# A change to a kernel

A Trainium2 kernel in Tile for eight cores. Each change is traced through the code before it is run; then its result is given, and at the end why.

## The inputs

From the reference program:

~~~python
D_MODEL = 1024
BATCH = 1
SEQ = 2048
DEPTH = 1
SSM_WIDTH = D_MODEL // 2
SSM_GROUP = 16
SSM_GROUPS = SSM_WIDTH // SSM_GROUP
SSM_STATE = 64
SB_HEAD_DIM = 64
SB_WIDTH = D_MODEL // 2
SB_HEADS = SB_WIDTH // SB_HEAD_DIM
MIX_WIDTH = SSM_WIDTH + SB_WIDTH
IN_WIDTH = SSM_WIDTH + 3 * SB_WIDTH
Q_BLOCK = 128
MEM_LEN = 256
XA_HEADS = 4
XA_HEAD_DIM = 128
XA_WIDTH = XA_HEADS * XA_HEAD_DIM
D_FF = 4 * D_MODEL
NORM_EPS = 1e-6
DT_MIN = 1e-3
DT_MAX = 1e-1
kernel_name = "hymba_s5_stickbreaking_block"
~~~

The reference program's inputs, by name, type and shape, before any split over the cores:

~~~text
x: bfloat16 [1, 2048, 1024]
mem: bfloat16 [1, 256, 1024]
g_mix: bfloat16 [1, 1024]
w_in: bfloat16 [1, 1024, 2048]
ssm_a_re: bfloat16 [1, 32, 64]
ssm_a_im: bfloat16 [1, 32, 64]
ssm_log_dt: bfloat16 [1, 32]
ssm_b_re: bfloat16 [1, 32, 64, 16]
ssm_b_im: bfloat16 [1, 32, 64, 16]
ssm_c_re: bfloat16 [1, 32, 16, 64]
ssm_c_im: bfloat16 [1, 32, 16, 64]
ssm_d: bfloat16 [1, 512]
ssm_w_glu: bfloat16 [1, 512, 512]
sb_g_q: bfloat16 [1, 64]
sb_g_k: bfloat16 [1, 64]
g_out_ssm: bfloat16 [1, 512]
g_out_sb: bfloat16 [1, 512]
w_out: bfloat16 [1, 1024, 1024]
g_xa: bfloat16 [1, 1024]
g_mem: bfloat16 [1, 1024]
xa_w_q: bfloat16 [1, 1024, 512]
xa_w_kv: bfloat16 [1, 1024, 1024]
xa_g_q: bfloat16 [1, 128]
xa_g_k: bfloat16 [1, 128]
xa_w_o: bfloat16 [1, 512, 1024]
g_mlp: bfloat16 [1, 1024]
w_up: bfloat16 [1, 1024, 4096]
w_down: bfloat16 [1, 4096, 1024]
~~~

## The kernel

This version passes the check below. Parts that the changes do not touch are left out, as marked.

~~~python
import numpy as np
import ml_dtypes
import concourse.bass as bass
from concourse import mybir
F32 = mybir.dt.float32
F16 = mybir.dt.float16
I32 = mybir.dt.int32
BF16 = mybir.dt.bfloat16
AF = mybir.ActivationFunctionType
OP = mybir.AluOpType
AX = mybir.AxisListType
P = 128
R = 8
GROUPS = [list(range(8))]
EPS = 1e-6
BSCALE = 32.0
MAGIC = 12582912.0
NRING = 19
TWO_PI = 6.283185307179586
def input_shard_spec():
    eight = ("core_a", "core_b", "hbm")
    return {
        "ssm_a_re": (None, eight, None),
        "ssm_a_im": (None, eight, None),
        "ssm_log_dt": (None, eight),
        "ssm_b_re": (None, eight, None, None),
        "ssm_b_im": (None, eight, None, None),
        "ssm_c_re": (None, eight, None, None),
        "ssm_c_im": (None, eight, None, None),
        "ssm_d": (None, eight),
    }
def bc(ap, n):
    return ap.unsqueeze(2).broadcast_to([ap.shape[0], ap.shape[1], n])
def kernel(tc, ins, outs):
    nc = tc.nc
    out = outs[0]
    V, A, G, T, S = nc.vector, nc.scalar, nc.gpsimd, nc.tensor, nc.sync
# ... lines 38 to 40 left out
    with es:
        sb = es.enter_context(tc.tile_pool(name="sb", bufs=1))
        wk = es.enter_context(tc.tile_pool(name="wk", bufs=2))
        ps = es.enter_context(tc.tile_pool(name="ps", bufs=2, space=bass.MemoryType.PSUM))
        es.enter_context(tc.manual_schedule())
        def big(name):
            return ps.tile([P, 2, 512], F32, name=name, tag="big", bufs=2)
        def ring(name):
            return sb.tile([P, 4096], BF16, name=name, tag="ring", bufs=NRING)
        def k2(name, shape=(P, 1024), dt=F16):
            return wk.tile(list(shape), dt, name=name, tag="k2", bufs=3)
        def k1(name, shape=(P, 512), dt=F16):
            return wk.tile(list(shape), dt, name=name, tag="k1", bufs=2)
        def bank(name, tag="s", dt=F32):
            return ps.tile([P, 512 if dt == F32 else 1024], dt, name=name, tag=tag, bufs=2)
# ... lines 56 to 61 left out
        NP_ = 17
        NPH = NP_ + 256
# ... lines 64 to 66 left out
        kidx_d = nc.inline_tensor(np.concatenate([np.tile(ks, (P, 1)), sgn], axis=1).astype(np.float32), "kidx")
        x_sb = [sb.tile([P, 1024], BF16, name=f"x{t}") for t in range(2)]
        for t in range(2):
            S.dma_start(x_sb[t][:], ins["x"][0, bass.ds(pid * P + 1024 * t, P), :])
        kc = sb.tile([P, 4 * P], BF16, name="kc")
        small = sb.tile([P, 2048], BF16, name="small", tag="y2")
        npos = [0]
        def tiny(rows, dt=BF16):
            npos[0] += P
            v = small[0:rows, npos[0] - P:npos[0]]
            return v if dt == BF16 else v.bitcast(dt)
        s5 = sb.tile([P, 2048], F32, name="s5", tag="x2t")
        pos = [0]
        def carve(shape, dt=F32):
            n = int(np.prod(shape))
            w = n if dt == F32 else (n + 1) // 2
            v = s5[:, pos[0]:pos[0] + w]
            pos[0] += w
            if dt != F32:
                v = v.bitcast(dt)[:, 0:n]
            if len(shape) == 2:
                v = v.rearrange("p (a b) -> p a b", a=shape[0])
            elif len(shape) == 3:
                v = v.rearrange("p (a b c) -> p a b c", a=shape[0], b=shape[1])
            return v
        gm, gst, gqs = tiny(8), tiny(26), tiny(2)
        ast, dsk, gso = tiny(8), tiny(1), tiny(8)
# ... lines 94 to 96 left out
        b_sb = carve([2, 4, 16], BF16)
        cst = carve([P], BF16)[0:64]
# ... lines 99 to 113 left out
        ident = kc[:, 0:P].bitcast(F16)
# ... lines 115 to 117 left out
        ORDER = (1, 0, 2, 3)
# ... lines 119 to 126 left out
        send1 = ring("send1")[:].bitcast(F16).rearrange("p (r t a i) -> p r t a i", r=8, t=2, a=2)
        memt = sb.tile([P, 2, 1024], BF16, name="memt", tag="yT")
# ... lines 129 to 137 left out
        spr = [ring(f"sp{i}")[:] for i in range(4)]
        ring_sp0 = spr[0]
        spb = [v.rearrange("p (u n) -> p u n", u=8) for v in spr]
        mg = sb.tile([P, 4096], BF16, name="mg", tag="mg")
# ... lines 142 to 146 left out
        def wo_src(c, hf):
            return ins["w_out"][0, 512 * hf:512 * hf + 512, c * 512:(c + 1) * 512].rearrange("(r p) n -> p r n", p=64)
# ... lines 149 to 156 left out
        tin = sb.tile([P, 16], F32, name="tin")
# ... lines 158 to 161 left out
        mhalf = sb.tile([P, 4], F32, name="mhalf")
        G.memset(mhalf[:], -0.5)
        def rpow(dst, src, scale, n, pool=True, scr=None, eps=EPS):
# ... lines 165 to 168 left out
            if scr is None:
                scr = [wk.tile([P, 4], F32, name=nm, tag=nm, bufs=1) for nm in ("nms", "nt")]
# ... lines 171 to 177 left out
        def sumsq(xt, h, ss, on_act):
            if on_act:
                A.activation(h, xt, AF.Square, accum_out=ss)
            else:
                V.tensor_tensor_reduce(h, xt, xt, 1.0, 0.0, OP.mult, OP.add, ss)
        def trans(h, name, gains, dst, tag):
            pt = ps.tile([P, 1024], F16, name="pt_" + name, tag=tag, bufs=2)
            for q in range(2):
                for k in range(4 * q, 4 * q + 4):
                    T.transpose(pt[:, k * P:(k + 1) * P], h[:, k * P:(k + 1) * P], ident)
                V.tensor_tensor(dst[:, 4 * q:4 * q + 4], pt[:, 512 * q:512 * q + 512].rearrange("p (k t) -> p k t", k=4),
                                bc(gains[:, 4 * q:4 * q + 4], P), OP.mult)
        def norm_T(xt, name, gains, dst, rs, tag="s"):
            h = k2("h")
            ss = wk.tile([P, 1], F32, name="ss", tag="ss", bufs=2)
            sumsq(xt, h[:], ss[:], True)
            rpow(rs, ss[:], 1.0 / 1024, 1)
            V.tensor_scalar(h[:], xt, rs, None, OP.mult)
            yield
            trans(h, name, gains, dst, tag)
            yield
        def scaled_T(t, name, gains, dst):
            h, junk = k2("h"), k2("junk")
            V.tensor_scalar(h[:], x2[t], rx[:, t:t + 1], None, OP.mult)
            ss = wk.tile([P, 1], F32, name="ss", tag="ss", bufs=2)
            A.activation(junk[:], x2[t], AF.Square, accum_out=ss[:])
            trans(h, name, gains, dst, "big")
            V.tensor_scalar(ss[:], ss[:], 1.0 / 1024, EPS, OP.mult, OP.add)
            return ss
        def run(*gens):
            gens = list(gens)
            while gens:
                for g_ in list(gens):
                    try:
                        next(g_)
                    except StopIteration:
                        gens.remove(g_)
        def take(g_, n):
            for _ in range(n):
                try:
                    next(g_)
                except StopIteration:
                    return
        def run2(main, n, other):
            for _ in other:
                take(main, n)
            for _ in main:
                pass
        def par(*gens):
            gens = list(gens)
            while gens:
                for g_ in list(gens):
                    try:
                        next(g_)
                    except StopIteration:
                        gens.remove(g_)
                yield
        def chain(*gens):
            for g_ in gens:
                yield from g_
        gm16, gq16, af = tiny(8, F16), tiny(2, F16), k1("af", (8, P), F32)[:]
        i32 = carve([8])[0:8]
        V.tensor_copy(gm16, gm)
        ptg0 = bank("ptg0", dt=F16, tag="o")
        T.transpose(ptg0[:, 0:8], gm16, ident[0:8, 0:8])
        gmT = sb.tile([P, 8], F32, name="gmT")
        V.tensor_copy(gmT[:], ptg0[:, 0:8])
        V.tensor_copy(i32, ident[0:8, 0:8])
        V.tensor_copy(gq16, gqs)
        V.tensor_copy(af, ast)
        hT = [sb.tile([P, 8, P], F16, name=f"hT{t}", tag=f"hT{t}") for t in range(2)]
        run(*[norm_T(x_sb[t][:], f"a{t}", gmT[:], hT[t][:], rx[:, t:t + 1]) for t in range(2)])
        V.tensor_tensor(rx2, rx, rx, OP.mult)
        V.tensor_scalar(ep2, rx2, EPS, None, OP.mult)
        pta = bank("pta", tag="o")
        T.transpose(pta[:, 0:8], af, i32)
        ptq0 = bank("ptq0", dt=F16, tag="o")
        T.transpose(ptq0[:, 0:2], gq16, ident[0:2, 0:2])
        gqk = sb.tile([P, 2], F32, name="gqk")
        lam, dt_, ld, rd = carve([2, 4]), carve([4]), carve([2, 4]), carve([4])
        mag = carve([4, NP_])
        ssc = carve([2, 4 * NP_]).rearrange("p a (g k) -> p a g k", g=4)
        ap_ = carve([2, 4 * NP_]).rearrange("p a (g k) -> p a g k", g=4)
        sxf = sxr[:].bitcast(F32)
        BAz = sxr[:, 0:2048].bitcast(F16).rearrange("p (g s n) -> p g s n", g=4, s=8)
        u1, u2 = (sxf[:, 1024 + 512 * i:1536 + 512 * i].rearrange("p (g s c) -> p g s c", g=4, s=8) for i in range(2))
        bb, bA = carve([2, 4, 16]), carve([2, 4, 16])
        t4 = carve([4, 16])
        sm = carve([6, 4])
        phf = ring_sp0.bitcast(F32)
        pf, pr_ = (phf[:, 1024 * i:1024 * i + 1024].rearrange("p (g c) -> p g c", g=4) for i in range(2))
        sinr, cosr = tab[:, 0], tab[:, 1]
        def pw(a, i, lo, n):
            return ap_[:, i, :, lo:lo + n].unsqueeze(3).broadcast_to([P, 4, n, 16])
        def rep(v, n):
            return v.unsqueeze(2).broadcast_to([P, 4, n, 16])
        def kb_(lo, n):
            return kidx[:, lo:lo + n].unsqueeze(1).broadcast_to([P, 4, n])
        def frac(f_, r_, lo, n):
            V.tensor_tensor(f_, kb_(lo, n), bc(ld[:, 1], n), OP.mult)
            V.tensor_scalar(r_, f_, MAGIC, MAGIC, OP.add, OP.subtract)
            V.tensor_tensor(f_, f_, r_, OP.subtract)
        def cosine(tc_):
            G.tensor_tensor(tc_, tc_, tc_, OP.mult)
            G.tensor_scalar(tc_, tc_, -2.0, 1.0, OP.mult, OP.add)
        G.memset(BAz, 0.0)
        c16t = carve([2, P], F16)[0:64]
        cf = spr[1].bitcast(F32)
        v1, v2 = (cf[:, 512 * i:512 * i + 512].rearrange("p (g s c) -> p g s c", g=4, s=8) for i in range(2))
        cA = cf[:, 1024:1152].rearrange("p (i g c) -> p i g c", i=2, g=4)
        t4c = cf[:, 1152:1216].rearrange("p (g c) -> p g c", g=4)
        CA = cf[:, 1280:1536].bitcast(F16).rearrange("p (g s c) -> p g s c", g=4, s=8)
        Bz = cf[:, 1536:1792].bitcast(F16).rearrange("p (g n) -> p g n", g=4)
        CAz = misc[:, 0:2048].bitcast(F16).rearrange("p (g s n) -> p g s n", g=4, s=8)
        G.memset(CAz, 0.0)
        G.memset(Bz, 0.0)
        def prep():
            V.tensor_copy(lam, pta[:, 0:8].rearrange("p (a g) -> p a g", a=2))
            A.activation(dt_, ldt, AF.Exp)
            V.tensor_tensor(ld, lam, dt_.unsqueeze(1).broadcast_to([P, 2, 4]), OP.mult)
            V.tensor_scalar(ld[:, 1], ld[:, 1], 1.0 / TWO_PI, None, OP.mult)
            V.tensor_tensor(mag, kb_(0, NP_), bc(ld[:, 0], NP_), OP.mult)
            V.tensor_scalar(rd, ld[:, 1], MAGIC, MAGIC, OP.add, OP.subtract)
            A.activation(mag, mag, AF.Exp)
            V.tensor_tensor(ld[:, 1], ld[:, 1], rd, OP.subtract)
            sfr = k1("sfr", (P, 2, 4, NP_), F32)
            frac(sfr[:, 0], sfr[:, 1], 0, NP_)
            A.activation(ssc[:, 0], sfr[:, 0], AF.Sin, scale=TWO_PI * (1 - 1e-7))
            A.activation(ssc[:, 1], sfr[:, 0], AF.Sin, scale=TWO_PI / 2)
            cosine(ssc[:, 1])
            V.tensor_copy(c16t[:, 0, 0:64], cst[:, 0:64])
            V.tensor_scalar(c16t[:, 0, 64:128], cst[:, 64:128], -1.0, None, OP.mult)
            V.tensor_scalar(c16t[:, 1, 0:64], cst[:, 64:128], -1.0, None, OP.mult)
            V.tensor_scalar(c16t[:, 1, 64:128], cst[:, 0:64], -1.0, None, OP.mult)
            V.tensor_copy(b_sb[64:128], b_sb[0:64])
            V.tensor_copy(gqk[:], ptq0[:, 0:2])
            V.tensor_tensor(gqk[:, 0:1], gqk[:, 0:1], gqk[:, 1:2], OP.mult)
            V.tensor_scalar(gqk[:, 0:1], gqk[:, 0:1], 64 ** -0.5, None, OP.mult)
            yield
            frac(pf, pr_, NP_, 256)
            A.activation(sinr, pf, AF.Sin, scale=kidx[:, NPH:NPH + 1])
            A.activation(cosr, pf, AF.Sin, scale=TWO_PI / 2)
            cosine(cosr)
            V.tensor_tensor(ap_[:, 0], mag, ssc[:, 1], OP.mult)
            V.tensor_tensor(ap_[:, 1], mag, ssc[:, 0], OP.mult)
            ptc = bank("ptc", dt=F16, tag="o")
            for i in range(2):
                T.transpose(ptc[:, i * 64:(i + 1) * 64], c16t[:, i], ident[0:64, 0:64])
            V.tensor_scalar(cA, ptc[:, 0:128].rearrange("p (i g c) -> p i g c", i=2, g=4),
                            1.0 / BSCALE, None, OP.mult)
            G.tensor_tensor(v1, rep(cA[:, 0], 8), pw(ap_, 0, 1, 8), OP.mult)
            G.tensor_tensor(v2, rep(cA[:, 1], 8), pw(ap_, 1, 1, 8), OP.mult)
            for g in range(4):
                G.tensor_tensor(CAz[:, g, :, 16 * g:16 * g + 16], v1[:, g], v2[:, g], OP.add)
            G.tensor_tensor(CA[:, :, 0, :], cA[:, 0], bc(ap_[:, 0, :, 0], 16), OP.mult)
            G.tensor_tensor(t4c, cA[:, 1], bc(ap_[:, 1, :, 0], 16), OP.mult)
            G.tensor_tensor(CA[:, :, 0, :], CA[:, :, 0, :], t4c, OP.add)
            G.tensor_tensor(CA[:, :, 1:8, :], v1[:, :, 0:7], v2[:, :, 0:7], OP.add)
            yield
            V.tensor_scalar(sm[:, 0], ap_[:, 0, :, 1], -1.0, None, OP.add)
            ai1 = ap_[:, 1, :, 1]
            V.tensor_tensor(sm[:, 1], lam[:, 0], lam[:, 0], OP.mult)
            V.tensor_tensor(sm[:, 2], lam[:, 1], lam[:, 1], OP.mult)
            V.tensor_tensor(sm[:, 1], sm[:, 1], sm[:, 2], OP.add)
            V.reciprocal(sm[:, 1], sm[:, 1])
            V.tensor_scalar(sm[:, 1], sm[:, 1], BSCALE, None, OP.mult)
            V.tensor_tensor(sm[:, 2], sm[:, 0], lam[:, 0], OP.mult)
            V.tensor_tensor(sm[:, 3], ai1, lam[:, 1], OP.mult)
            V.tensor_tensor(sm[:, 2], sm[:, 2], sm[:, 3], OP.add)
            V.tensor_tensor(sm[:, 4], sm[:, 2], sm[:, 1], OP.mult)
            V.tensor_tensor(sm[:, 2], ai1, lam[:, 0], OP.mult)
            V.tensor_tensor(sm[:, 3], sm[:, 0], lam[:, 1], OP.mult)
            V.tensor_tensor(sm[:, 2], sm[:, 2], sm[:, 3], OP.subtract)
            V.tensor_tensor(sm[:, 5], sm[:, 2], sm[:, 1], OP.mult)
            V.tensor_tensor(bb[:, 0], b_sb[:, 0], bc(sm[:, 4], 16), OP.mult)
            V.tensor_tensor(t4, b_sb[:, 1], bc(sm[:, 5], 16), OP.mult)
            V.tensor_tensor(bb[:, 0], bb[:, 0], t4, OP.subtract)
            V.tensor_tensor(bb[:, 1], b_sb[:, 1], bc(sm[:, 4], 16), OP.mult)
            V.tensor_tensor(t4, b_sb[:, 0], bc(sm[:, 5], 16), OP.mult)
            V.tensor_tensor(bb[:, 1], bb[:, 1], t4, OP.add)
            V.tensor_copy(bA[0:64, 0], bb[0:64, 0])
            V.tensor_scalar(bA[0:64, 1], bb[0:64, 1], -1.0, None, OP.mult)
            V.tensor_copy(bA[64:128, 0], bb[64:128, 1])
            V.tensor_copy(bA[64:128, 1], bb[64:128, 0])
            yield
            V.tensor_tensor(u1, rep(bA[:, 0], 8), pw(ap_, 0, 9, 8), OP.mult)
            V.tensor_tensor(u2, rep(bA[:, 1], 8), pw(ap_, 1, 9, 8), OP.mult)
            for g in range(4):
                V.tensor_tensor(BAz[:, g, :, 16 * g:16 * g + 16], u1[:, g], u2[:, g], OP.add)
            yield
        SLOT = {1: 0, 2: 2, 3: 3, 0: 1}
        def send_blocks(ab):
            for t in range(2):
                pt = bank("ptx", dt=F16)
                for h in range(8):
                    T.transpose(pt[:, h * P:(h + 1) * P],
                                pnt[:, t, h, 2 * ab:2 * ab + 2, :].rearrange("p a d -> p (a d)"), ident)
                pv = pt[:].rearrange("p (h t) -> p h t", h=8)
                if ab == 1:
                    V.tensor_scalar(send1[0:64, :, t, 1], pv[0:64], gqk[0:64, 0:1], None, OP.mult)
                    A.copy(send1[64:128, :, t, 1], pv[64:128])
                else:
                    A.copy(send1[0:64, :, t, 0], pv[0:64])
                    V.tensor_copy(send1[64:128, :, t, 0, :].rearrange("p h (s c) -> p h c s", s=8),
                                  pv[64:128].rearrange("p h (c s) -> p h c s", s=8))
        prp = prep()
        def proj(j):
            if j == 0:
                pj = [bank(f"pj0{t}", tag="o")[:] for t in range(2)]
            else:
                pjb = big(f"pj{j}")
                pj = [pjb[:, t] for t in range(2)]
            for t in range(2):
                for k in range(8):
                    T.matmul(pj[t], lhsT=hT[t][:, k], rhs=w_in[j][:, k], start=(k == 0), stop=(k == 7))
            src = [v.rearrange("p (h d) -> p h d", h=8) for v in pj]
            dst = pnt[:, :, :, SLOT[j], :]
            if j in (1, 2):
                s8 = wk.tile([P, 16], F32, name="s8", tag="s8", bufs=2)
                for t in range(2):
                    sq = k2("sq", (P, 8, 64), F32)
                    A.activation(sq[:], src[t], AF.Square)
                    V.tensor_reduce(s8[:, 8 * t:8 * t + 8], sq[:], AX.X, OP.add)
                rpow(s8[:], s8[:], 1.0 / 64, 16, False, scr16)
                yield
                for t in range(2):
                    V.tensor_tensor(dst[:, t], src[t], bc(s8[:, 8 * t:8 * t + 8], 64), OP.mult)
            else:
                A.copy(dst[:, 0], src[0])
                V.tensor_copy(dst[:, 1], src[1])
            yield
        q_, u_, k_, v_ = (proj(j) for j in ORDER)
        take(prp, 1)
        take(q_, 1)
        take(u_, 1)
        take(prp, 1)
        take(q_, 1)
        take(k_, 1)
        send_blocks(0)
        take(prp, 1)
        g16 = tiny(26, F16)
        V.tensor_copy(g16, gst)
        ptg = bank("ptg", dt=F16, tag="o")
        T.transpose(ptg[:, 0:26], g16, ident[0:26, 0:26])
        gT = sb.tile([P, 26], F32, name="gT")
        V.tensor_copy(gT[:], ptg[:, 0:26])
        V.tensor_tensor(gqk[:, 1:2], gT[:, 24:25], gT[:, 25:26], OP.mult)
        V.tensor_scalar(gqk[:, 1:2], gqk[:, 1:2], 128 ** -0.5, None, OP.mult)
        memT = [sb.tile([P, 8, P], F16, name=f"memT{t}", tag=f"hT{t}") for t in range(2)]
        mrs = wk.tile([P, 2], F32, name="mrs", tag="rs", bufs=2)
        mg_ = [norm_T(memt[:, t], f"m{t}", gT[:, 8:16], memT[t][:], mrs[:, t:t + 1]) for t in range(2)]
        for g_ in mg_:
            take(g_, 1)
        take(v_, 1)
        take(k_, 1)
        send_blocks(1)
        run(prp)
        for g_ in mg_:
            take(g_, 1)
        r1 = sb.tile([P, R, 2, 2, P], F16, name="r1", tag="r1")
        with tc.collective(replica_groups=GROUPS, shared_outs=[r1[:]], sems=1) as cc:
            (recv,) = cc.sems
            inc = cc.remote_dma_broadcast_einops(
                r1[:].rearrange("p r t a i -> p r (t a i)"),
                send1[:].rearrange("p r t a i -> p r (t a i)"),
                remote_sem=recv, rearrange="R p S f -> S p R f")
            cc.wait_inc(recv, inc, acquire=[r1[:]])
        go16 = tiny(8, F16)
        V.tensor_copy(go16, gso)
        ptg3 = bank("ptg3", dt=F16, tag="o")
        T.transpose(ptg3[:, 0:8], go16, ident[0:8, 0:8])
        goT = sb.tile([P, 8], F32, name="goT")
        V.tensor_scalar(goT[0:64], ptg3[0:64, 0:8], 0.5, None, OP.mult)
        V.tensor_copy(goT[64:128], ptg3[64:128, 0:8])
        for g in range(4):
            V.tensor_copy(Bz[:, g].rearrange("p (h n) -> p h n", h=2)[:, :, 16 * g:16 * g + 16],
                          BAz[:, g, 7, 16 * g:16 * g + 16].unsqueeze(1).broadcast_to([P, 2, 16]))
        pK = ps.tile([P, 8, 64], F32, name="pK", tag="s", bufs=2)
        for g in range(4):
            T.matmul(pK[:, :, 16 * g:16 * g + 16], lhsT=Bz[:, g], rhs=CA[:, g], start=True, stop=True)
        Kt = carve([8, 64], F16)
        d16 = tiny(1, F16)
        V.tensor_copy(d16, dsk)
        ptd = bank("ptd", dt=F16, tag="o")
        T.transpose(ptd[:, 0:1], d16, ident[0:1, 0:1])
        dT = carve([1])
        V.tensor_copy(dT, ptd[:, 0:1])
        V.memset(Kt[64:128, 0], 0.0)
        V.tensor_copy(Kt[0:64, 1:8], pK[0:64, 1:8])
        V.tensor_copy(Kt[64:128, 2:8], pK[64:128, 1:7])
        for h in range(2):
            V.scalar_tensor_tensor(Kt[64 * h:64 * h + 64, h], ident[64 * h:64 * h + 64, 64 * h:64 * h + 64],
                                   dT[64 * h:64 * h + 64], pK[64 * h:64 * h + 64, 0], OP.mult, OP.add)
        Min = sb.tile([P, 4, 4, P], F16, name="Min", tag="y2")
        for hb in range(2):
            ptm = bank("ptm", dt=F16)
            for i in range(8):
                g, m = 2 * hb + i // 4, i % 4
                T.transpose(ptm[:, i * P:(i + 1) * P], BAz[:, g, 2 * m:2 * m + 2].rearrange("p s n -> p (s n)"), ident)
            A.copy(Min[:, 2 * hb:2 * hb + 2], ptm[:].rearrange("p (g m n) -> p g m n", g=2, m=4))
        kxT = sb.tile([P, 4, 256], F16, name="kxT")
        vx = sb.tile([P, 2, 512], F16, name="vx")
        def mem_kv():
            kns = []
            for t in range(2):
                pk = [bank(f"pk{t}", tag="s"), bank(f"pv{t}", tag="o")]
                for c in range(2):
                    for k in range(8):
                        T.matmul(pk[c][:], lhsT=memT[t][:, k], rhs=wkv[c][:, k], start=(k == 0), stop=(k == 7))
                A.copy(vx[:, t], pk[1][:])
                src = pk[0][:].rearrange("p (h d) -> p h d", h=4)
                sq = k2("sqk", (P, 4, P), F32)
                A.activation(sq[:], src, AF.Square)
                s8 = wk.tile([P, 4], F32, name="s4", tag="s4", bufs=2)
                V.tensor_reduce(s8[:], sq[:], AX.X, OP.add)
                rpow(s8[:], s8[:], 1.0 / 128, 4, False)
                kn = k1("kn", (P, 4, P))
                V.tensor_tensor(kn[:], src, bc(s8[:], P), OP.mult)
                kns.append(kn)
                yield
            pt = bank("ptk", dt=F16, tag="o")
            for t in range(2):
                for h in range(4):
                    T.transpose(pt[:, (4 * t + h) * P:(4 * t + h + 1) * P], kns[t][:, h], ident)
            V.tensor_scalar(kxT[:].rearrange("p h (t m) -> p t h m", t=2), pt[:].rearrange("p (t h m) -> p t h m", t=2, h=4),
                            gqk[:, 1:2], None, OP.mult)
            yield
        kvg = mem_kv()
        take(kvg, 2)
        wup, wdn = [], []
        def load_mlp(n_up, n_dn):
            while len(wup) < n_up:
                b = len(wup)
                wup.append(ring(f"wup{b}")[:].rearrange("p (k n) -> p k n", k=8))
                S.dma_start(wup[b], wup_d[b])
            while len(wdn) < n_dn:
                b = len(wdn)
                wdn.append(ring(f"wdn{b}")[:].rearrange("p (f n) -> p f n", f=4))
                S.dma_start(wdn[b], wdn_d[b])
        def gate(ap):
            S.dma_start(scrap, ap)
# ... lines 519 to 525 left out
        def kblk(b):
            return r1[0:64, b % 8, b // 8, 1, :]
        def qblk(c, lo):
            r0 = (4 * c) % 8
            return r1[0:64, r0 + lo:r0 + 4, c // 2, 0, :]
        def spu(c, kb, n=1):
            u = (0, 4, 12, 24)[c] + kb
            u %= 32
            if n == 1:
                return spb[u // 8][:, u % 8]
            return spb[u // 8][:, u % 8:u % 8 + n]
        def soft(c):
            for i in (3, 2, 1, 0):
                kb = 4 * c + i
                pz = big("pz")
                w = 512 - P * i
                T.matmul(pz[:, 0, P * i:512], lhsT=kblk(kb), rhs=qblk(c, i), start=True, stop=True)
                T.matmul(pz[:, 0, P * i:P * i + P], lhsT=ident, rhs=negm, start=False, stop=True,
                         skip_group_check=True)
                A.activation(spu(c, kb)[:, P * i:512], pz[:, 0, P * i:512], AF.Softplus)
                yield
            for kb in range(4 * c - 1, -1, -2):
                pz = big("pz")
                for e in range(2):
                    T.matmul(pz[:, e], lhsT=kblk(kb - 1 + e), rhs=qblk(c, 0), start=True, stop=True)
                A.activation(spu(c, kb - 1, 2), pz[:], AF.Softplus)
                yield
        dvn = misc[:, 3072:4096].bitcast(F16).rearrange("p (b d) -> p b d", b=16)
        def attend(pair):
            st = {c: (bank(f"pS{c}"), bank(f"po{c}", tag="o")) for c in pair}
            late = {}
            def finish(c):
                if c not in late:
                    return
                kb, lo, pr, first = late.pop(c)
                pS, po = st[c]
                if kb > 0:
                    T.matmul(pS[:, lo:512], lhsT=triB, rhs=spu(c, kb)[:, lo:512],
                             start=False, stop=True, skip_group_check=True)
                T.matmul(po[64:128, lo:512], lhsT=dvn[:, kb], rhs=pr[:, lo:512],
                         start=first, stop=True, skip_group_check=True)
            for step in range(4 * pair[1] + 4):
                for c in pair:
# ... lines 569 to 577 left out
                    pr = wk.tile([P, 512], F16, name="pr", tag="pr", bufs=2)
# ... lines 579 to 585 left out
            for c in pair:
                t, r0 = c // 2, (4 * c) % 8
                pov = st[c][1][64:128, :].rearrange("p (r i) -> p r i", r=4)
                dst = yT[64:128, r0:r0 + 4, t, :]
                V.tensor_tensor(dst[:, :, 1:P], pov[:, :, 1:P], vT[:, r0:r0 + 4, t, 0:P - 1], OP.add)
                if r0:
                    V.tensor_tensor(dst[:, :, 0], pov[:, :, 0], vT[:, r0 - 1:r0 + 3, t, P - 1], OP.add)
                else:
                    V.tensor_tensor(dst[:, 1:4, 0], pov[:, 1:4, 0], vT[:, 0:3, t, P - 1], OP.add)
                    if t == 0:
                        V.tensor_copy(dst[:, 0:1, 0], pov[:, 0:1, 0])
                    else:
                        V.tensor_tensor(dst[:, 0:1, 0], pov[:, 0:1, 0], vT[:, 7:8, 0, P - 1], OP.add)
                yield
        X = sxf.rearrange("p (a g c) -> p a g c", a=2, g=4)
        Xr, X2 = X[:, 0], X[:, 1]
        U2 = sb.tile([P, 4, 256], F16, name="U2", tag="hT0")
# ... lines 603 to 608 left out
        for t in range(2):
            V.tensor_tensor(dv[:, t, :, 1:P], vT[:, :, t, 0:P - 1], vT[:, :, t, 1:P], OP.subtract)
            V.tensor_tensor(dv[:, t, 1:8, 0], vT[:, 0:7, t, P - 1], vT[:, 1:8, t, 0], OP.subtract)
        V.tensor_scalar(dv[:, 0, 0:1, 0], vT[:, 0:1, 0, 0], -1.0, None, OP.mult)
        V.tensor_tensor(dv[:, 1, 0:1, 0], vT[:, 7:8, 0, P - 1], vT[:, 0:1, 1, 0], OP.subtract)
        Sp = misc[:, 2048:3072].bitcast(F16).rearrange("p (g c) -> p g c", g=4)
        def s5_states():
            V.memset(Sp[:, :, 0:1], 0.0)
            for h in range(2):
                px = bank(f"px{h}")
                pxv = px[:].rearrange("p (b c) -> p b c", b=2)
                gs = slice(2 * h, 2 * h + 2)
                for g in range(2):
                    for m in range(4):
                        T.matmul(pxv[:, g], lhsT=Min[:, 2 * h + g, m], rhs=U2[:, m], start=(m == 0), stop=(m == 3))
                    yield
                V.tensor_tensor(Xr[:, gs], pxv, cosr[:, gs], OP.mult)
# ... lines 626 to 628 left out
                for g in range(2 * h, 2 * h + 2):
                    V.tensor_tensor_scan(Xr[:, g], mag[:, g, 8:9].broadcast_to([P, 256]), Xr[:, g], 0.0, OP.mult, OP.add)
                V.tensor_tensor(X2[0:64, gs], Xr[64:128, gs], sinr[64:128, gs], OP.mult)
                V.tensor_tensor(X2[64:128, gs], Xr[0:64, gs], sinr[0:64, gs], OP.mult)
                V.tensor_tensor(Xr[:, gs], Xr[:, gs], cosr[:, gs], OP.mult)
                V.tensor_tensor(Sp[:, gs, 1:256], Xr[:, gs, 0:255], X2[:, gs, 0:255], OP.subtract)
        sgen = chain(soft(0), soft(1), soft(2))
        take(sgen, 3)
        for _ in s5_states():
            take(sgen, 1)
        take(sgen, 3)
        run(kvg)
        ptv = bank("ptv", dt=F16, tag="o")
        for b in range(16):
            T.transpose(ptv[:, b * 64:(b + 1) * 64], dvT[64:128, b * P:(b + 1) * P], ident[64:128, 64:128])
        V.tensor_copy(dvn, ptv[:].rearrange("p (b d) -> p b d", b=16))
        run(sgen)
        yT = sb.tile([P, R, 2, P], F16, name="yT", tag="yT")
        pys = {}
        def s5_out():
            for q in range(2):
                py = big(f"py{q}")
                pys[q] = pyv = py[:].rearrange("p a (b c) -> p (a b) c", b=2)
                for s4 in range(4):
                    sp_ = q * 4 + s4
                    for m in range(sp_ // 2 + 1):
                        T.matmul(pyv[0:64, s4], lhsT=Kt[:, sp_ - 2 * m], rhs=U2[:, m], start=(m == 0), stop=False)
                    for g in range(4):
                        T.matmul(pyv[0:64, s4], lhsT=CAz[:, g, sp_], rhs=Sp[:, g], start=False, stop=(g == 3))
                    yield
        at = attend((0, 1))
        take(at, 4)
        for _ in s5_out():
            take(at, 1)
        run(at)
        for q in range(2):
# ... lines 665 to 668 left out
        y2 = sb.tile([P, R, 2, P], F16, name="y2", tag="y2")
        def exchange(dst, src):
            with tc.collective(replica_groups=GROUPS, shared_outs=[dst], sems=1) as cc:
                (recv,) = cc.sems
                inc = cc.remote_dma_broadcast_einops(dst, src, remote_sem=recv, rearrange="R p S f -> S p R f")
                cc.wait_inc(recv, inc, acquire=[dst])
        exchange(y2[64:128, :, 0, :], yT[64:128, :, 0, :])
        exchange(y2[0:64].rearrange("p r t i -> p r (t i)"), yT[0:64].rearrange("p r t i -> p r (t i)"))
        V.memset(ones, 1.0)
        x2t = sb.tile([P, 2, 1024], F32, name="x2t", tag="x2t")
        x2 = [x2t[:, t] for t in range(2)]
        def mixer_half(t, hf, yv, add_to, tag):
            lo = 64 * hf
            ysq, yw = k2("ysq", (P, 8, P)), k2("yw", (P, 8, P))
            V.tensor_tensor(yw[lo:lo + 64], yv, bc(goT[lo:lo + 64, :], P), OP.mult)
            V.tensor_tensor(ysq[lo:lo + 64], yv, yv, OP.mult)
            yield
            pa = big("pa")
            for c in range(2):
                for r in range(R):
                    T.matmul(pa[:, c], lhsT=yw[lo:lo + 64, r], rhs=wo[c][lo:lo + 64, r],
                             start=(r == 0), stop=(r == R - 1))
                if c == 0:
                    yield
            pst = big("pst") if tag == "big" else bank("pst", tag=tag)
            pv = pst[:, 0, 0:1] if tag == "big" else pst[:, 0:1]
            for r in range(R):
                T.matmul(pv, lhsT=ysq[lo:lo + 64, r], rhs=ones[lo:lo + 64, 0:1], start=(r == 0), stop=(r == R - 1))
# ... lines 697 to 700 left out
        def glu(t):
# ... lines 702 to 709 left out
            pt = ps.tile([P, 1024], F16, name="ptgl", tag="big", bufs=2)
# ... lines 711 to 715 left out
        def xattn(t, pool):
            h2T = sb.tile([P, 8, P], F16, name=f"h2T{t}", tag=f"hT{t}")
# ... lines 718 to 726 left out
            s8 = wk.tile([P, 4], F32, name="s4q", tag="s4", bufs=2)
# ... lines 728 to 733 left out
            pt = ps.tile([P, 1024], F16, name="ptq", tag="big", bufs=2)
# ... lines 735 to 743 left out
            mx = wk.tile([P, 4], F32, name="mx", tag="mx", bufs=2)
            V.tensor_reduce(mx[:], scv, AX.X, OP.max, negate=True)
            pe = k2("pe", (P, 4, 256))
            sm4 = wk.tile([P, 4], F32, name="sm4", tag="sm4", bufs=2)
# ... lines 748 to 755 left out
            pt = ps.tile([P, 1024], F16, name="ptp", tag="big", bufs=2)
# ... lines 757 to 779 left out
        def mlp_norm(t):
            h3T = sb.tile([P, 8, P], F16, name=f"h3T{t}", tag=f"hT{t}")
            act[t] = (sb.tile([P, 32, P], BF16, name=f"act{t}", tag=("r1", "mg")[t]), h3T)
            ss = scaled_T(t, f"f{t}", gT[:, 16:24], h3T)
            V.tensor_scalar(ss[:], ss[:], rx2[:, t:t + 1], None, OP.mult)
            V.reciprocal(cm[:, t:t + 1], ss[:])
            yield
        def mlp_up(t, act_ok):
            a, h3T = act[t]
            for fq in range(8):
                pu = ps.tile([P, 4, P], F32, name="pu", tag="o", bufs=2)
# ... lines 791 to 802 left out
        def mlp_down(t):
            a, _ = act[t]
            for c in range(2):
# ... lines 806 to 811 left out
                of = wk.tile([P, 512], BF16, name="of", tag="pr", bufs=2)
# ... lines 813 to 855 left out
~~~

## The check

Each version is built for the chip and then run in the instruction-level simulator with its race detector on. The run must end, and the outputs must be finite and agree with the reference within bounds. A version can fail by a data race, a semaphore race, a deadlock, NaN or inf, wrong values, a read of memory that it has not written, or a refusal by the build. The simulator fills memory that was never written with NaN and refuses most reads of bytes that still belong to an earlier tile. Tile gives a tile its slot at its first write; tiles of one tag take their slots in the order in which the code first writes them, while other ready work may be reordered; a deadlock over slots is found when the kernel is built.

## Change 1, to the kernel above

~~~diff
--- before.py
+++ after.py
@@ -273,10 +273,10 @@
             return v.unsqueeze(2).broadcast_to([P, 4, n, 16])
         def kb_(lo, n):
             return kidx[:, lo:lo + n].unsqueeze(1).broadcast_to([P, 4, n])
-        def frac(f_, r_, lo, n):
-            V.tensor_tensor(f_, kb_(lo, n), bc(ld[:, 1], n), OP.mult)
-            V.tensor_scalar(r_, f_, MAGIC, MAGIC, OP.add, OP.subtract)
-            V.tensor_tensor(f_, f_, r_, OP.subtract)
+        def frac(E, f_, r_, lo, n):
+            E.tensor_tensor(f_, kb_(lo, n), bc(ld[:, 1], n), OP.mult)
+            E.tensor_scalar(r_, f_, MAGIC, MAGIC, OP.add, OP.subtract)
+            E.tensor_tensor(f_, f_, r_, OP.subtract)
         def cosine(tc_):
             G.tensor_tensor(tc_, tc_, tc_, OP.mult)
             G.tensor_scalar(tc_, tc_, -2.0, 1.0, OP.mult, OP.add)
@@ -294,71 +294,58 @@
         def prep():
             V.tensor_copy(lam, pta[:, 0:8].rearrange("p (a g) -> p a g", a=2))
             A.activation(dt_, ldt, AF.Exp)
-            V.tensor_tensor(ld, lam, dt_.unsqueeze(1).broadcast_to([P, 2, 4]), OP.mult)
-            V.tensor_scalar(ld[:, 1], ld[:, 1], 1.0 / TWO_PI, None, OP.mult)
-            V.tensor_tensor(mag, kb_(0, NP_), bc(ld[:, 0], NP_), OP.mult)
-            V.tensor_scalar(rd, ld[:, 1], MAGIC, MAGIC, OP.add, OP.subtract)
+            G.tensor_tensor(ld, lam, dt_.unsqueeze(1).broadcast_to([P, 2, 4]), OP.mult)
+            G.tensor_scalar(ld[:, 1], ld[:, 1], 1.0 / TWO_PI, None, OP.mult)
+            G.tensor_tensor(mag, kb_(0, NP_), bc(ld[:, 0], NP_), OP.mult)
+            G.tensor_scalar(rd, ld[:, 1], MAGIC, MAGIC, OP.add, OP.subtract)
             A.activation(mag, mag, AF.Exp)
-            V.tensor_tensor(ld[:, 1], ld[:, 1], rd, OP.subtract)
+            G.tensor_tensor(ld[:, 1], ld[:, 1], rd, OP.subtract)
             sfr = k1("sfr", (P, 2, 4, NP_), F32)
-            frac(sfr[:, 0], sfr[:, 1], 0, NP_)
+            frac(G, sfr[:, 0], sfr[:, 1], 0, NP_)
             A.activation(ssc[:, 0], sfr[:, 0], AF.Sin, scale=TWO_PI * (1 - 1e-7))
             A.activation(ssc[:, 1], sfr[:, 0], AF.Sin, scale=TWO_PI / 2)
             cosine(ssc[:, 1])
-            V.tensor_copy(c16t[:, 0, 0:64], cst[:, 0:64])
-            V.tensor_scalar(c16t[:, 0, 64:128], cst[:, 64:128], -1.0, None, OP.mult)
-            V.tensor_scalar(c16t[:, 1, 0:64], cst[:, 64:128], -1.0, None, OP.mult)
-            V.tensor_scalar(c16t[:, 1, 64:128], cst[:, 0:64], -1.0, None, OP.mult)
-            V.tensor_copy(b_sb[64:128], b_sb[0:64])
+            G.tensor_copy(c16t[:, 0, 0:64], cst[:, 0:64])
+            G.tensor_scalar(c16t[:, 0, 64:128], cst[:, 64:128], -1.0, None, OP.mult)
+            G.tensor_scalar(c16t[:, 1, 0:64], cst[:, 64:128], -1.0, None, OP.mult)
+            G.tensor_scalar(c16t[:, 1, 64:128], cst[:, 0:64], -1.0, None, OP.mult)
+            G.tensor_copy(b_sb[64:128], b_sb[0:64])
             V.tensor_copy(gqk[:], ptq0[:, 0:2])
-            V.tensor_tensor(gqk[:, 0:1], gqk[:, 0:1], gqk[:, 1:2], OP.mult)
-            V.tensor_scalar(gqk[:, 0:1], gqk[:, 0:1], 64 ** -0.5, None, OP.mult)
-            yield
-            frac(pf, pr_, NP_, 256)
+            G.tensor_tensor(gqk[:, 0:1], gqk[:, 0:1], gqk[:, 1:2], OP.mult)
+            G.tensor_scalar(gqk[:, 0:1], gqk[:, 0:1], 64 ** -0.5, None, OP.mult)
+            yield
+            frac(V, pf, pr_, NP_, 256)
             A.activation(sinr, pf, AF.Sin, scale=kidx[:, NPH:NPH + 1])
             A.activation(cosr, pf, AF.Sin, scale=TWO_PI / 2)
             cosine(cosr)
-            V.tensor_tensor(ap_[:, 0], mag, ssc[:, 1], OP.mult)
-            V.tensor_tensor(ap_[:, 1], mag, ssc[:, 0], OP.mult)
-            ptc = bank("ptc", dt=F16, tag="o")
-            for i in range(2):
-                T.transpose(ptc[:, i * 64:(i + 1) * 64], c16t[:, i], ident[0:64, 0:64])
-            V.tensor_scalar(cA, ptc[:, 0:128].rearrange("p (i g c) -> p i g c", i=2, g=4),
-                            1.0 / BSCALE, None, OP.mult)
-            G.tensor_tensor(v1, rep(cA[:, 0], 8), pw(ap_, 0, 1, 8), OP.mult)
-            G.tensor_tensor(v2, rep(cA[:, 1], 8), pw(ap_, 1, 1, 8), OP.mult)
-            for g in range(4):
-                G.tensor_tensor(CAz[:, g, :, 16 * g:16 * g + 16], v1[:, g], v2[:, g], OP.add)
-            G.tensor_tensor(CA[:, :, 0, :], cA[:, 0], bc(ap_[:, 0, :, 0], 16), OP.mult)
-            G.tensor_tensor(t4c, cA[:, 1], bc(ap_[:, 1, :, 0], 16), OP.mult)
-            G.tensor_tensor(CA[:, :, 0, :], CA[:, :, 0, :], t4c, OP.add)
-            G.tensor_tensor(CA[:, :, 1:8, :], v1[:, :, 0:7], v2[:, :, 0:7], OP.add)
-            yield
-            V.tensor_scalar(sm[:, 0], ap_[:, 0, :, 1], -1.0, None, OP.add)
+            G.tensor_tensor(ap_[:, 0], mag, ssc[:, 1], OP.mult)
+            G.tensor_tensor(ap_[:, 1], mag, ssc[:, 0], OP.mult)
+            yield
+            G.tensor_scalar(sm[:, 0], ap_[:, 0, :, 1], -1.0, None, OP.add)
             ai1 = ap_[:, 1, :, 1]
-            V.tensor_tensor(sm[:, 1], lam[:, 0], lam[:, 0], OP.mult)
-            V.tensor_tensor(sm[:, 2], lam[:, 1], lam[:, 1], OP.mult)
-            V.tensor_tensor(sm[:, 1], sm[:, 1], sm[:, 2], OP.add)
+            G.tensor_tensor(sm[:, 1], lam[:, 0], lam[:, 0], OP.mult)
+            G.tensor_tensor(sm[:, 2], lam[:, 1], lam[:, 1], OP.mult)
+            G.tensor_tensor(sm[:, 1], sm[:, 1], sm[:, 2], OP.add)
             V.reciprocal(sm[:, 1], sm[:, 1])
-            V.tensor_scalar(sm[:, 1], sm[:, 1], BSCALE, None, OP.mult)
-            V.tensor_tensor(sm[:, 2], sm[:, 0], lam[:, 0], OP.mult)
-            V.tensor_tensor(sm[:, 3], ai1, lam[:, 1], OP.mult)
-            V.tensor_tensor(sm[:, 2], sm[:, 2], sm[:, 3], OP.add)
-            V.tensor_tensor(sm[:, 4], sm[:, 2], sm[:, 1], OP.mult)
-            V.tensor_tensor(sm[:, 2], ai1, lam[:, 0], OP.mult)
-            V.tensor_tensor(sm[:, 3], sm[:, 0], lam[:, 1], OP.mult)
-            V.tensor_tensor(sm[:, 2], sm[:, 2], sm[:, 3], OP.subtract)
-            V.tensor_tensor(sm[:, 5], sm[:, 2], sm[:, 1], OP.mult)
-            V.tensor_tensor(bb[:, 0], b_sb[:, 0], bc(sm[:, 4], 16), OP.mult)
-            V.tensor_tensor(t4, b_sb[:, 1], bc(sm[:, 5], 16), OP.mult)
-            V.tensor_tensor(bb[:, 0], bb[:, 0], t4, OP.subtract)
-            V.tensor_tensor(bb[:, 1], b_sb[:, 1], bc(sm[:, 4], 16), OP.mult)
-            V.tensor_tensor(t4, b_sb[:, 0], bc(sm[:, 5], 16), OP.mult)
-            V.tensor_tensor(bb[:, 1], bb[:, 1], t4, OP.add)
-            V.tensor_copy(bA[0:64, 0], bb[0:64, 0])
-            V.tensor_scalar(bA[0:64, 1], bb[0:64, 1], -1.0, None, OP.mult)
-            V.tensor_copy(bA[64:128, 0], bb[64:128, 1])
-            V.tensor_copy(bA[64:128, 1], bb[64:128, 0])
+            G.tensor_scalar(sm[:, 1], sm[:, 1], BSCALE, None, OP.mult)
+            G.tensor_tensor(sm[:, 2], sm[:, 0], lam[:, 0], OP.mult)
+            G.tensor_tensor(sm[:, 3], ai1, lam[:, 1], OP.mult)
+            G.tensor_tensor(sm[:, 2], sm[:, 2], sm[:, 3], OP.add)
+            G.tensor_tensor(sm[:, 4], sm[:, 2], sm[:, 1], OP.mult)
+            G.tensor_tensor(sm[:, 2], ai1, lam[:, 0], OP.mult)
+            G.tensor_tensor(sm[:, 3], sm[:, 0], lam[:, 1], OP.mult)
+            G.tensor_tensor(sm[:, 2], sm[:, 2], sm[:, 3], OP.subtract)
+            G.tensor_tensor(sm[:, 5], sm[:, 2], sm[:, 1], OP.mult)
+            G.tensor_tensor(bb[:, 0], b_sb[:, 0], bc(sm[:, 4], 16), OP.mult)
+            G.tensor_tensor(t4, b_sb[:, 1], bc(sm[:, 5], 16), OP.mult)
+            G.tensor_tensor(bb[:, 0], bb[:, 0], t4, OP.subtract)
+            G.tensor_tensor(bb[:, 1], b_sb[:, 1], bc(sm[:, 4], 16), OP.mult)
+            G.tensor_tensor(t4, b_sb[:, 0], bc(sm[:, 5], 16), OP.mult)
+            G.tensor_tensor(bb[:, 1], bb[:, 1], t4, OP.add)
+            G.tensor_copy(bA[0:64, 0], bb[0:64, 0])
+            G.tensor_scalar(bA[0:64, 1], bb[0:64, 1], -1.0, None, OP.mult)
+            G.tensor_copy(bA[64:128, 0], bb[64:128, 1])
+            G.tensor_copy(bA[64:128, 1], bb[64:128, 0])
             yield
             V.tensor_tensor(u1, rep(bA[:, 0], 8), pw(ap_, 0, 9, 8), OP.mult)
             V.tensor_tensor(u2, rep(bA[:, 1], 8), pw(ap_, 1, 9, 8), OP.mult)
@@ -377,9 +364,9 @@
                     V.tensor_scalar(send1[0:64, :, t, 1], pv[0:64], gqk[0:64, 0:1], None, OP.mult)
                     A.copy(send1[64:128, :, t, 1], pv[64:128])
                 else:
-                    A.copy(send1[0:64, :, t, 0], pv[0:64])
-                    V.tensor_copy(send1[64:128, :, t, 0, :].rearrange("p h (s c) -> p h c s", s=8),
-                                  pv[64:128].rearrange("p h (c s) -> p h c s", s=8))
+                    V.tensor_copy(send1[0:64, :, t, 0], pv[0:64])
+                    A.copy(send1[64:128, :, t, 0, :].rearrange("p h (s c) -> p h c s", s=8),
+                           pv[64:128].rearrange("p h (c s) -> p h c s", s=8))
         prp = prep()
         def proj(j):
             if j == 0:
@@ -404,8 +391,22 @@
                     V.tensor_tensor(dst[:, t], src[t], bc(s8[:, 8 * t:8 * t + 8], 64), OP.mult)
             else:
                 A.copy(dst[:, 0], src[0])
-                V.tensor_copy(dst[:, 1], src[1])
-            yield
+                A.copy(dst[:, 1], src[1])
+            yield
+        def c_side():
+            ptc = bank("ptc", dt=F16, tag="o")
+            for i in range(2):
+                T.transpose(ptc[:, i * 64:(i + 1) * 64], c16t[:, i], ident[0:64, 0:64])
+            V.tensor_scalar(cA, ptc[:, 0:128].rearrange("p (i g c) -> p i g c", i=2, g=4),
+                            1.0 / BSCALE, None, OP.mult)
+            G.tensor_tensor(v1, rep(cA[:, 0], 8), pw(ap_, 0, 1, 8), OP.mult)
+            G.tensor_tensor(v2, rep(cA[:, 1], 8), pw(ap_, 1, 1, 8), OP.mult)
+            for g in range(4):
+                G.tensor_tensor(CAz[:, g, :, 16 * g:16 * g + 16], v1[:, g], v2[:, g], OP.add)
+            G.tensor_tensor(CA[:, :, 0, :], cA[:, 0], bc(ap_[:, 0, :, 0], 16), OP.mult)
+            G.tensor_tensor(t4c, cA[:, 1], bc(ap_[:, 1, :, 0], 16), OP.mult)
+            G.tensor_tensor(CA[:, :, 0, :], CA[:, :, 0, :], t4c, OP.add)
+            G.tensor_tensor(CA[:, :, 1:8, :], v1[:, :, 0:7], v2[:, :, 0:7], OP.add)
         q_, u_, k_, v_ = (proj(j) for j in ORDER)
         take(prp, 1)
         take(q_, 1)
@@ -413,8 +414,10 @@
         take(prp, 1)
         take(q_, 1)
         take(k_, 1)
+        take(prp, 1)
         send_blocks(0)
-        take(prp, 1)
+        take(k_, 1)
+        take(v_, 1)
         g16 = tiny(26, F16)
         V.tensor_copy(g16, gst)
         ptg = bank("ptg", dt=F16, tag="o")
@@ -428,8 +431,6 @@
         mg_ = [norm_T(memt[:, t], f"m{t}", gT[:, 8:16], memT[t][:], mrs[:, t:t + 1]) for t in range(2)]
         for g_ in mg_:
             take(g_, 1)
-        take(v_, 1)
-        take(k_, 1)
         send_blocks(1)
         run(prp)
         for g_ in mg_:
@@ -442,39 +443,6 @@
                 send1[:].rearrange("p r t a i -> p r (t a i)"),
                 remote_sem=recv, rearrange="R p S f -> S p R f")
             cc.wait_inc(recv, inc, acquire=[r1[:]])
-        go16 = tiny(8, F16)
-        V.tensor_copy(go16, gso)
-        ptg3 = bank("ptg3", dt=F16, tag="o")
-        T.transpose(ptg3[:, 0:8], go16, ident[0:8, 0:8])
-        goT = sb.tile([P, 8], F32, name="goT")
-        V.tensor_scalar(goT[0:64], ptg3[0:64, 0:8], 0.5, None, OP.mult)
-        V.tensor_copy(goT[64:128], ptg3[64:128, 0:8])
-        for g in range(4):
-            V.tensor_copy(Bz[:, g].rearrange("p (h n) -> p h n", h=2)[:, :, 16 * g:16 * g + 16],
-                          BAz[:, g, 7, 16 * g:16 * g + 16].unsqueeze(1).broadcast_to([P, 2, 16]))
-        pK = ps.tile([P, 8, 64], F32, name="pK", tag="s", bufs=2)
-        for g in range(4):
-            T.matmul(pK[:, :, 16 * g:16 * g + 16], lhsT=Bz[:, g], rhs=CA[:, g], start=True, stop=True)
-        Kt = carve([8, 64], F16)
-        d16 = tiny(1, F16)
-        V.tensor_copy(d16, dsk)
-        ptd = bank("ptd", dt=F16, tag="o")
-        T.transpose(ptd[:, 0:1], d16, ident[0:1, 0:1])
-        dT = carve([1])
-        V.tensor_copy(dT, ptd[:, 0:1])
-        V.memset(Kt[64:128, 0], 0.0)
-        V.tensor_copy(Kt[0:64, 1:8], pK[0:64, 1:8])
-        V.tensor_copy(Kt[64:128, 2:8], pK[64:128, 1:7])
-        for h in range(2):
-            V.scalar_tensor_tensor(Kt[64 * h:64 * h + 64, h], ident[64 * h:64 * h + 64, 64 * h:64 * h + 64],
-                                   dT[64 * h:64 * h + 64], pK[64 * h:64 * h + 64, 0], OP.mult, OP.add)
-        Min = sb.tile([P, 4, 4, P], F16, name="Min", tag="y2")
-        for hb in range(2):
-            ptm = bank("ptm", dt=F16)
-            for i in range(8):
-                g, m = 2 * hb + i // 4, i % 4
-                T.transpose(ptm[:, i * P:(i + 1) * P], BAz[:, g, 2 * m:2 * m + 2].rearrange("p s n -> p (s n)"), ident)
-            A.copy(Min[:, 2 * hb:2 * hb + 2], ptm[:].rearrange("p (g m n) -> p g m n", g=2, m=4))
         kxT = sb.tile([P, 4, 256], F16, name="kxT")
         vx = sb.tile([P, 2, 512], F16, name="vx")
         def mem_kv():
@@ -502,8 +470,43 @@
             V.tensor_scalar(kxT[:].rearrange("p h (t m) -> p t h m", t=2), pt[:].rearrange("p (t h m) -> p t h m", t=2, h=4),
                             gqk[:, 1:2], None, OP.mult)
             yield
+        go16 = tiny(8, F16)
+        V.tensor_copy(go16, gso)
+        ptg3 = bank("ptg3", dt=F16, tag="o")
+        T.transpose(ptg3[:, 0:8], go16, ident[0:8, 0:8])
+        goT = sb.tile([P, 8], F32, name="goT")
+        V.tensor_scalar(goT[0:64], ptg3[0:64, 0:8], 0.5, None, OP.mult)
+        V.tensor_copy(goT[64:128], ptg3[64:128, 0:8])
+        d16 = tiny(1, F16)
+        V.tensor_copy(d16, dsk)
+        ptd = bank("ptd", dt=F16, tag="o")
+        T.transpose(ptd[:, 0:1], d16, ident[0:1, 0:1])
+        dT = carve([1])
+        V.tensor_copy(dT, ptd[:, 0:1])
         kvg = mem_kv()
         take(kvg, 2)
+        Min = sb.tile([P, 4, 4, P], F16, name="Min", tag="y2")
+        for hb in range(2):
+            ptm = bank("ptm", dt=F16)
+            for i in range(8):
+                g, m = 2 * hb + i // 4, i % 4
+                T.transpose(ptm[:, i * P:(i + 1) * P], BAz[:, g, 2 * m:2 * m + 2].rearrange("p s n -> p (s n)"), ident)
+            A.copy(Min[:, 2 * hb:2 * hb + 2], ptm[:].rearrange("p (g m n) -> p g m n", g=2, m=4))
+        c_side()
+        Kt = carve([8, 64], F16)
+        def lag_kernels():
+            for g in range(4):
+                V.tensor_copy(Bz[:, g].rearrange("p (h n) -> p h n", h=2)[:, :, 16 * g:16 * g + 16],
+                              BAz[:, g, 7, 16 * g:16 * g + 16].unsqueeze(1).broadcast_to([P, 2, 16]))
+            pK = ps.tile([P, 8, 64], F32, name="pK", tag="o", bufs=2)
+            for g in range(4):
+                T.matmul(pK[:, :, 16 * g:16 * g + 16], lhsT=Bz[:, g], rhs=CA[:, g], start=True, stop=True)
+            V.memset(Kt[64:128, 0], 0.0)
+            V.tensor_copy(Kt[0:64, 1:8], pK[0:64, 1:8])
+            V.tensor_copy(Kt[64:128, 2:8], pK[64:128, 1:7])
+            for h in range(2):
+                V.scalar_tensor_tensor(Kt[64 * h:64 * h + 64, h], ident[64 * h:64 * h + 64, 64 * h:64 * h + 64],
+                                       dT[64 * h:64 * h + 64], pK[64 * h:64 * h + 64, 0], OP.mult, OP.add)
         wup, wdn = [], []
         def load_mlp(n_up, n_dn):
             while len(wup) < n_up:
@@ -638,6 +641,7 @@
             take(sgen, 1)
         take(sgen, 3)
         run(kvg)
+        lag_kernels()
         ptv = bank("ptv", dt=F16, tag="o")
         for b in range(16):
             T.transpose(ptv[:, b * 64:(b + 1) * 64], dvT[64:128, b * P:(b + 1) * P], ident[64:128, 64:128])
~~~

### Trace

1. The diff, hunk by hunk.
 - `frac` takes an engine `E`.
 - `prep` moves many small ops from V to G (`ld`, `mag`, `rd`, `c16t`, `b_sb`, `gqk`, `ap_`, `sm`, `bb`, `bA`). Its `ptc`/`cA`/`v1`/`v2`/`CAz`/`CA` part leaves.
 - `send_blocks(0)` swaps A and V on the two halves of `send1`.
 - `proj` for j = 0, 3 uses A for both copies.
 - New `c_side()` holds the removed part; `ptc` keeps tag "o".
 - The takes of `prp`, `k_`, `v_` move earlier.
 - `goT`, `dT`, `Min` move around `mem_kv`. The `Bz`, `pK`, `Kt` work becomes `lag_kernels()`, with `pK` tag "s" → "o".
 - `lag_kernels()` is called after `run(kvg)`, before `ptv`.

2. Engine legality of the G ops. GpSimd may not touch PSUM. In the moved lines the sources are `lam`, `dt_`, `ld`, `rd`, `kidx`, `sfr`, `cst`, `b_sb`, `gqk`, `mag`, `ssc`, `ap_`, `sm`, `t4`, `bb`: all SBUF. The three PSUM reads in `prep` and `c_side`, namely `V.tensor_copy(lam, pta...)`, `V.tensor_copy(gqk[:], ptq0[:, 0:2])` and `V.tensor_scalar(cA, ptc...)`, stay on V. No PSUM operand reaches G. The copy `G.tensor_copy(b_sb[64:128], b_sb[0:64])` shifts partitions by 64; the Trainium skill does not say that GpSimd refuses it. A G op that reads partitions another Q7 core wrote does need a semaphore per the Trainium skill (GPSIMD Engine Reference). This copy reads DMA-loaded rows, and its consumers `bb` read rows 64–127 in place, so a shifted read of a previous G result occurs nowhere: `bA[64:128, 0]` reads `bb[64:128, 1]`.

3. Calls of `frac`: `frac(G, sfr[:, 0], sfr[:, 1], 0, NP_)` and `frac(V, pf, pr_, NP_, 256)`. Both match the new signature.

4. Segments of `prep`. There are four yields. take 1: to the first yield. take 2: `pf`, `sinr`, `cosr`, `ap_`. take 3: `sm` to `bA`. `run(prp)`: `u1`, `u2`, `BAz`. `ap_` is written before segment 3 reads it, and `c_side` comes later than all.

5. `proj` and PSUM. `big` has two slots: pj1, pj2, pj3 in order. q is finished before k starts; `take(k_,1)` finishes k before `take(v_,1)` opens pj3. `send_blocks(0)` reads slots 0 and 1 of `pnt`: `SLOT[1]=0`, `SLOT[0]=1`, so q and u, both written by `take(q_,1)` twice and `take(u_,1)` once. u is j = 0: no early yield, so one take writes it. `send_blocks(1)` reads slots 2 and 3: k after its second take, v after its first (j = 3, no rpow yield). Good. `memT` reuses `hT0/hT1`; its first write is in `trans`, at the second round of takes on `mg_`, after v's matmuls. No cycle.

6. `send_blocks` halves: each of the two rows-ranges is still written once, 0:64 by V and 64:128 by A. The A copy reads PSUM and writes SBUF with the same rearrangement. Fine.

7. `small`, tag "y2", shared with `Min`. `Min`'s first write needs the last reader of `small` gone. Readers `go16`, `d16`, `ptg3`'s and `ptd`'s transposes are all above `Min`. Nothing in `c_side` or `lag_kernels` touches `tiny`. `dT` and `Kt` are carves of `s5`; the total carved is unchanged. Closed.

8. Does `c_side` lose its buffers before it runs? `c16t`, `ap_` are in `s5`; `cA`, `v1`, `v2`, `CA`, `Bz` are in `spr[1]`; `CAz` is in `misc[:, 0:2048]`. The call precedes `sgen = chain(soft(0), soft(1), soft(2))`, so no `soft` write is earlier.

9. Is `CA` or `Bz` overwritten by `soft` before `lag_kernels`? `spb[1]` is u = 8..15. `CA` is f32 1280..1535, bf16 2560..3071, i.e. u = 13; `Bz` is bf16 3072..3583, u = 14. The takes by hand: 3 + one per `s5_states` yield (2 h × 2 g = 4 in the printed lines; lines 626 to 628 are left out) + 3 = 10. `soft(0)` has 4 yields and an empty second loop. `soft(1)` has 4 and then kb = 3, 1: 2. Ten in all, so `soft(2)` has not begun. `soft(1)` wrote u = 8..11 (`v1`, `v2`, already read) and u = 4..7. `soft(2)` reaches u = 12..15 only at its end, in `run(sgen)`, after `lag_kernels`. Both survive.

10. And `BAz`, the other operand? `lag_kernels` reads `BAz[:, g, 7, 16 * g:16 * g + 16]` to fill `Bz`. Definition: `BAz = sxr[:, 0:2048].bitcast(F16)`, with g = 4, s = 8, hence n = 64 (two s make the 128 of a transpose), 2-byte elements, bytes 0..4095. Also `sxf = sxr[:].bitcast(F32)` and `X = sxf.rearrange("p (a g c) -> p a g c", a=2, g=4)`, `Xr = X[:, 0]`. With c = 256 (the scan broadcasts to `[P, 256]`), `Xr` is f32 0..1023, bytes 0..4095 of the same tile: exactly `BAz`.

11. Who writes `Xr` before `lag_kernels`? `s5_states` does `V.tensor_tensor(Xr[:, gs], pxv, cosr[:, gs], OP.mult)`, then the scan into `Xr[:, g]`, then the `cosr` product, for gs = 0:2 and 2:4: every column. The loop `for _ in s5_states(): take(sgen, 1)` exhausts it; then come `take(sgen, 3)`, `run(kvg)`, `lag_kernels()`. In the version before, the `Bz` copies stood before `mem_kv`, so `BAz` was still alive. `Min` transposes still precede `s5_states`; only the `Bz` read comes too late. `BAz` and `Xr` are views of one live tile, so no slot refusal arises; Tile orders the read after the write, so there is no race either.

12. What does `Bz` receive? For g = 0 the f16 elements are 448..463, f32 `Xr` columns 224..231; for g = 3: 1536 + 448 + 48 = 2032..2047, f32 1016..1023, columns 248..255 of group 3. The even halves are the low 16 bits of fp32 scan products, whose bits are near uniform. An f16 with all five exponent bits set is NaN or inf: about 1 in 32. Low halves number 128 × 4 × 8 = 4096, so about 128 NaN or inf. The high halves give moderate finite numbers.

13. Propagation. `Bz` is `lhsT` over 128 partitions, 8 low-half columns per group and copy. One NaN or inf in a column spoils its row of `pK`: per column about 1 − (31/32)^128 ≈ 98 %. `pK` goes to `Kt` by V copies, and `Kt` enters `pyv[0:64, s4]` in `s5_out`, then `yT` and the exchange. An inf meeting finite `CA` gives inf, or NaN where signs mix or `CA` is 0.

14. Remaining places. `pK` tag "o": the allocation `ptk` before it is read by `kxT` in `run(kvg)`, and `ptv` follows; two slots rotate in order. `skip`-less starts into disjoint columns of one bank: each group finishes with its single matmul, so nothing is later accumulated. `attend` is partly left out; its outcome does not decide this.

15. Weighing. The one certain fault is the late read of `BAz` through `lag_kernels`, after `Xr` has replaced it, on every schedule that respects program order dependencies. Reinterpreted fp32 low halves make NaN or inf all but sure, ahead of mere wrong values. Forecast: the build and race detector accept it, and NaN or inf shows up from `Bz`/`pK` onward.

Verdict before the run: it produces NaN or inf (chance of passing: 3 in 100).

### Result

The version produced NaN or inf.

~~~text
concourse.bass_interp.WorkerFailure: Worker process crashed during simulation: 1 (exit code 1), 2 (exit code 1), 3 (exit code 1), 4 (exit code 1), 5 (exit code 1), 6 (exit code 1), 7 (exit code 1), 8 (exit code 1)
Worker 1 raised bass_rust.NonfiniteError: sxr_148 has 80 nan elements, 1.953125%
(The other workers' errors are in this exception's `raised`, and on stderr.)
~~~

## Trying a fix

Steps 10 to 12 found this. The message names `sxr`, the tile under `BAz` and `Xr`; 80 / 0.01953125 = 4096 = 128 × 2 × 16 elements, the size of one `Bz` copy's source. The copies must precede `s5_states`, while `pK` can stay late.

~~~diff
--- before.py
+++ after.py
@@ -493,10 +493,10 @@
                 T.transpose(ptm[:, i * P:(i + 1) * P], BAz[:, g, 2 * m:2 * m + 2].rearrange("p s n -> p (s n)"), ident)
             A.copy(Min[:, 2 * hb:2 * hb + 2], ptm[:].rearrange("p (g m n) -> p g m n", g=2, m=4))
+        for g in range(4):
+            V.tensor_copy(Bz[:, g].rearrange("p (h n) -> p h n", h=2)[:, :, 16 * g:16 * g + 16],
+                          BAz[:, g, 7, 16 * g:16 * g + 16].unsqueeze(1).broadcast_to([P, 2, 16]))
         c_side()
         Kt = carve([8, 64], F16)
         def lag_kernels():
-            for g in range(4):
-                V.tensor_copy(Bz[:, g].rearrange("p (h n) -> p h n", h=2)[:, :, 16 * g:16 * g + 16],
-                              BAz[:, g, 7, 16 * g:16 * g + 16].unsqueeze(1).broadcast_to([P, 2, 16]))
             pK = ps.tile([P, 8, 64], F32, name="pK", tag="o", bufs=2)
             for g in range(4):
~~~

`BAz` is complete after `run(prp)`, so the copies now read it before `Xr` replaces it. `Bz` occupies unit 14 of the softplus ring; ten printed takes end with `soft(1)`, whose units there are 8 to 11, so `Bz` and `CA` (unit 13) last until `lag_kernels`. No tile, slot or byte is added. The remaining risk is a later fault in `attend` or the output that the NaN hid. Chance of passing: 88 in 100.

The patched version passed the check.

The run confirms the cause: with the four copies ahead of `c_side()`, the check passes. It was not run on a chip. The patch cures the fault and gives up only the late place of those copies. The forecast's "ten printed takes" assumes that left-out lines 626 to 628 yield nothing; `soft(2)` would reach unit 14 only at its seventh take. Step 2's reasoning about the Pool reads of `b_sb` and `bb` remains to be mended.

## Why change 1 failed

`BAz` and `Xr` cover the same bytes of `sxr`, and keeping accesses in order does not restore an overwritten value. The rule comes from the code. Before the change, the `Bz` copies stood ahead of `s5_states`, which protected them.

On a chip the same late read would put wrong coefficients into `Bz`, then `pK`, `Kt` and `yT`, so the code itself shows harm there (not run).

The trace in hindsight. The forecast was right, by the real cause; steps 10 to 12 decided it.

Step 2 is false where it treats reading "in place" as staying on one core. Counted from the operand's start, `b_sb[64:128]` is written by cores 0 to 3, while the 128-row `bb` operations read those rows on cores 4 to 7. Its own example is a second case: `bA[64:128, 0]` is written by cores 0 to 3, which read rows of `bb` that cores 4 to 7 wrote. Both dependencies need a wait, which Tile adds; the patched version keeps these lines.

Step 15 is false in "shows up from `Bz`/`pK` onward": the message names `sxr`, the source of the copy.

Step 9 counted yields with lines 626 to 628 unseen. The results settle the late `BAz` read, and leave step 13's spread to `yT` unrun.

To carry over. When a change moves a read of a view later, list every view that overlaps its bytes and check that none of these bytes is written between the old place and the new one.
